# A change to a kernel

A Trainium2 kernel in Tile. Each change is traced through the code before it is run; then its result is given, and at the end why.

## The inputs

From the reference program:

~~~python
D_MODEL = 1024
BATCH = 1
SEQ = 1024
DEPTH = 2
GRID_W = 64
CTX_LEN = 256
HEAD_DIM = 64
ROPE_THETA = 10000.0
NORM_EPS = 1e-6
NEG_INF = -1e30
GLA_HEADS = 4
GLA_DK = 32
GLA_DV = 64
GLA_RANK = 16
GLA_NORMALIZER = 16.0
GLA_CHUNK = 64
GLA_W = GLA_HEADS * GLA_DV
SWA_HEADS = 8
SWA_KV_HEADS = 2
SWA_GROUP = SWA_HEADS // SWA_KV_HEADS
SWA_WINDOW = 128
SWA_BLOCK = 128
SWA_W = SWA_HEADS * HEAD_DIM
RWKV_HEADS = 4
RWKV_N = 64
RWKV_W = RWKV_HEADS * RWKV_N
RWKV_W_RANK = 64
RWKV_A_RANK = 64
RWKV_G_RANK = 128
RWKV_GN_EPS = 64e-5
MIX_W = GLA_W + SWA_W + RWKV_W
D_FF = -(-8 * D_MODEL // (3 * 256)) * 256
GLA_SIZES = (GLA_HEADS * GLA_DK, GLA_HEADS * GLA_DK, GLA_W, GLA_W, GLA_RANK, GLA_RANK)
SWA_SIZES = (SWA_W, SWA_KV_HEADS * HEAD_DIM, SWA_KV_HEADS * HEAD_DIM)
RWKV_SIZES = (RWKV_W, RWKV_W, RWKV_W, RWKV_W_RANK, RWKV_W_RANK, RWKV_A_RANK, RWKV_A_RANK, RWKV_G_RANK)
GLA_COLS = sum(GLA_SIZES)
SWA_COLS = sum(SWA_SIZES)
RWKV_COLS = sum(RWKV_SIZES)
def setup_inputs(seed: int = 0) -> dict:
    key = jax.random.key(seed)
    ks = iter(jax.random.split(key, 40))
    nrm = lambda shape, scale: scale * jax.random.normal(next(ks), shape, jnp.float32)
    L, D = DEPTH, D_MODEL
    shift_base = jnp.array([0.25, 0.5, 0.25], jnp.float32)[None, :, None]
    return {
        'x': nrm((BATCH, SEQ, D), 1.0),
        'c': nrm((BATCH, D), 1.0),
        'ctx': nrm((BATCH, CTX_LEN, D), 1.0),
        'c_ctx': nrm((D,), 1.0),
        'ada_w': nrm((L, D, 6 * D), 0.5 * D ** -0.5),
        'ada_b': nrm((L, 6 * D), 0.02),
        'norm_mix_g': 1.0 + nrm((L, D), 0.05),
        'norm_ffn_g': 1.0 + nrm((L, D), 0.05),
        'w_in': nrm((L, D, IN_COLS), D ** -0.5),
        'w_out': nrm((L, MIX_W, D), MIX_W ** -0.5),
        'gla_decay_w': nrm((L, 2, GLA_RANK, GLA_HEADS * GLA_DK), GLA_RANK ** -0.5),
        'gla_decay_b': nrm((L, 2, GLA_HEADS * GLA_DK), 0.1),
        'gla_norm_g': 1.0 + nrm((L, GLA_DV), 0.05),
        'swa_sink': nrm((L, SWA_HEADS), 0.5),
        'rwkv_shift_w': shift_base + nrm((L, 3, RWKV_COLS), 0.05),
        'rwkv_w0': -1.0 + nrm((L, 2, RWKV_W), 0.5),
        'rwkv_w2': nrm((L, 2, RWKV_W_RANK, RWKV_W), RWKV_W_RANK ** -0.5),
        'rwkv_a0': nrm((L, 2, RWKV_W), 0.1),
        'rwkv_a2': nrm((L, 2, RWKV_A_RANK, RWKV_W), RWKV_A_RANK ** -0.5),
        'rwkv_g2': nrm((L, RWKV_G_RANK, RWKV_W), RWKV_G_RANK ** -0.5),
        'rwkv_k_k': 0.85 + nrm((L, RWKV_W), 0.05),
        'rwkv_k_a': 1.0 + nrm((L, RWKV_W), 0.05),
        'rwkv_r_k': nrm((L, RWKV_HEADS, RWKV_N), 0.1),
        'rwkv_ln_g': 1.0 + nrm((L, RWKV_W), 0.05),
        'rwkv_ln_b': nrm((L, RWKV_W), 0.02),
        'ffn_w_gate': nrm((L, D, D_FF), D ** -0.5),
        'ffn_w_up': nrm((L, D, D_FF), D ** -0.5),
        'ffn_w_down': nrm((L, D_FF, D), D_FF ** -0.5),
        'final_norm_g': 1.0 + nrm((D,), 0.05),
    }
def setup_inputs(seed=0):
    import zlib
    import numpy as np
    out = dict(_drawn_inputs(seed))
    spreads = {}
    factors = {'norm_mix_g': 3.116,
     'gla_decay_b': 8.0,
     'gla_norm_g': 8.0,
     'swa_sink': 64.0,
     'rwkv_w2': 2.917,
     'rwkv_a0': 8.0,
     'rwkv_k_k': 53.413,
     'rwkv_k_a': 5.455,
     'rwkv_ln_g': 8.0,
     'rwkv_ln_b': 45.977,
     'norm_ffn_g': 6.187}
    for name, (base, spread) in spreads.items():
        noise = np.random.default_rng([zlib.crc32(name.encode()), seed]).standard_normal(out[name].shape)
        drawn = base * np.exp(spread * noise) if base else spread * noise
        out[name] = __import__('jax').numpy.asarray(drawn.astype(out[name].dtype))
    for name, factor in factors.items():
        out[name] = (out[name] * factor).astype(out[name].dtype)
    return out
~~~

## The kernel

This version passes the check below. Parts that the changes do not touch are left out, as marked.

~~~python
import math
from contextlib import ExitStack, nullcontext
import numpy as np
import concourse.bass as bass
import concourse.tile as tile
from concourse import mybir
from concourse._compat import with_exitstack
F32 = mybir.dt.float32
F32R = mybir.dt.float32r
U8 = mybir.dt.uint8
I32 = mybir.dt.int32
BF16 = mybir.dt.bfloat16
# ... lines 13 to 15 left out
PSUM = bass.MemoryType.PSUM
# ... lines 17 to 27 left out
P = 128
# ... lines 29 to 32 left out
T = SEQ + CTX
DEPTH = 2
DFF = 2816
NF = DFF // P
NT = T // P
NCOL = 22
GROUPS = [(0, 256), (256, 512), (768, 512)]
NC = T // 64
SIG = [1, 0, 9, 8, 7, 6, 5, 4, 3, 2]
SIGC = [c for t in SIG for c in (2 * t + 1, 2 * t)]
# ... lines 43 to 119 left out
def block_kernel(ctx: ExitStack, tc: tile.TileContext, a):
    nc = tc.nc
    V, S, G, SY = nc.vector, nc.scalar, nc.gpsimd, nc.sync
    class Tensor:
        t = 0.0
        def matmul(self, out, lhsT, rhs, **kw):
            n, k, m = math.prod(rhs.shape[1:]), lhsT.shape[0], math.prod(lhsT.shape[1:])
            if rhs.dtype == F32:
                self.t += n * 1.06 if k <= 32 else n * 0.9 if k == m == 64 else max(130.0 if m <= 64 else 215.0, n * 1.67)
            else:
                self.t += n / 2.4
            return nc.tensor.matmul(out, lhsT, rhs, **kw)
        def transpose(self, *args):
            self.t += 108.0
            return nc.tensor.transpose(*args)
    TE = Tensor()
# ... lines 136 to 144 left out
    def pool_of(name, bufs=1, side="left", space=None):
        kw = dict(space=space) if space is not None else dict(side=side)
        return tc.tile_pool(name=name, bufs=bufs, reuse_waits="tile", **kw) if space is not DRAM else \
# ... lines 148 to 172 left out
    Dall = [keep.tile([P, 4, NC], F32, name=f"Dall{l}") for l in range(DEPTH)]
# ... lines 174 to 179 left out
    cs = keep.tile([P, KD, 2], F32, name="cs")
    S.activation(cs.rearrange("p k s -> p s k"), cin, AF.Silu)
    def wide(pool):
        c32 = pool.tile([P, KD, 32], F32, name="c32")
        G.memset(c32, 0.0)
        G.tensor_copy(c32[:, :, 0:2], cs)
# ... lines 186 to 206 left out
    def ada_beside(l, r, buf, bank, alone):
# ... lines 208 to 210 left out
        for j in range(8):
            c0 = r * 2048 + j * 256
            for k in range(KD):
# ... lines 214 to 216 left out
                for s in range(2):
                    c = cs[:, k, s:s + 1]
# ... lines 219 to 234 left out
            S.copy(sb[j // 2 * 32:j // 2 * 32 + 32, j % 2 * 256:j % 2 * 256 + 256], ps[0:32, 0:256])
# ... lines 236 to 252 left out
    def ada_late(l, wpool, pool, pp, at):
# ... lines 254 to 284 left out
        at["ada", 0] = TE.t
    class Norm:
        def __init__(self, x, pool, pp, tag, bufs=1, own=None, apart=False, direct=None):
# ... lines 288 to 305 left out
        def sums(self, sq, n, first, last):
            for i in range(n // P):
                TE.matmul(self.st[:, i:i + 1], sq[:, i * P:(i + 1) * P], ones, start=(first and i == 0),
                          stop=(last and i == n // P - 1), skip_group_check=True)
        def rstd(self, g0, n):
# ... lines 311 to 318 left out
            rb = self.bank("ps_rb")
            for i in range(m):
                TE.matmul(rb[:, i * P:(i + 1) * P], r[:, i:i + 1].to_broadcast([P, P]), eye)
            return rb
        def modulated(self, l, w_, g0, n, h):
            rb = self.rstd(g0, n)
            s = 1 if g0 < CTX else 0
            for k in range(KD):
                t = self.pool.tile([P, 512], F32, name="nt", tag="tmp", bufs=5)
                B = mods[:, l, s, w_ * 24 + k:w_ * 24 + k + 1]
                V.scalar_tensor_tensor(t[:, :n], self.x(g0, n)[:, k], Am[:, l, w_, s, k:k + 1], rb[:, :n],
# ... lines 330 to 338 left out
    def split(dst, src):
        S.copy(dst[:, 0], src)
        V.tensor_tensor(dst[:, 1], src, dst[:, 0].bitcast(F32), ALU.subtract)
    def weight(pool, src, bufs=3, raws=2, cut=0):
# ... lines 343 to 370 left out
    d_ab = dram.tile([P, 4, NC, 4, 64], F32, name="d_ab")
# ... lines 372 to 376 left out
    d_gD = dram.tile([P, 2, NC], F32, name="d_gD")
# ... lines 378 to 383 left out
    def in_rwkv(l, h, wpool, pool, bpool, cpool, pp, first):
        lo = bpool.tile([P, 256], F32, name="lora")
        SY.dma_start(lo, a["lora"][l, :, 1024:1280])
# ... lines 387 to 400 left out
        def conv(*names):
# ... lines 402 to 408 left out
            for g0, n in GROUPS if first is None else GROUPS[::-1]:
                for nm, hl, rw in zip(names, hls, rws):
# ... lines 411 to 416 left out
                    S.copy(rw[:, g0 + o:g0 + o + n], ps[:, :n])
# ... lines 418 to 466 left out
        for nm in COLS[:9]:
# ... lines 468 to 472 left out
            elif nm == "lg":
# ... lines 474 to 476 left out
                for j in range(2):
                    for o, t0, n in out_pieces:
                        ps = aux("ps_gt")
                        TE.matmul(ps[:, :n], lo[:, j * P:(j + 1) * P], y[:, o:o + n])
                        gt = tmp("gt")
                        S.copy(gt[:, :n], ps[:, :n])
# ... lines 483 to 514 left out
    def tokens_of(aux, tmp, y, t0, n, dst):
# ... lines 516 to 519 left out
        S.copy(vt[:, :n], pt[:, :n])
        SY.dma_start(dst[:, t0 // P:(t0 + n) // P, :], vt[:, :n].rearrange("p (i c) -> p i c", c=P))
    def in_rest(l, h, cols, wpool, pool, own, ypool, pp, spawn):
# ... lines 523 to 526 left out
        def drain(nm, g0, n, ps):
            y = ypool.tile([P, 512], F32, name="in", bufs=2) if nm in ("gl", "gq", "gk") else tmp("in")
            scale = {"gq": 32.0 ** -0.5, "sq": 0.125}.get(nm[:2])
            if scale is None:
                S.copy(y[:, :n], ps[:, :n])
# ... lines 532 to 549 left out
            else:
# ... lines 551 to 562 left out
                S.copy(hl_[0][:, :n], y[:, :n])
# ... lines 564 to 625 left out
    def known(at, keys):
        def when():
            ts = [at.get(k) for k in keys if k[1] >= 0]
            return None if None in ts else max(ts, default=0)
        return when
    class Weave:
# ... lines 632 to 637 left out
        def run(self, manual=True, stay=()):
            with tc.manual_schedule(engines={mybir.EngineType.PE}) if manual else nullcontext():
                while any(j[0] not in stay for j in self.jobs):
                    best = None
                    for j in self.jobs:
                        if j[2] is not None:
                            t = j[2]()
                            if t is None:
                                continue
                            j[1], j[2] = max(j[1], t), None
                        if best is None or max(j[1], TE.t) < max(best[1], TE.t):
# ... lines 649 to 651 left out
                    if self.share:
                        self.recent = [v for v in self.recent if v[0] > t0 - 3400]
                        if sum(v[1] for v in self.recent) < self.share:
                            best = next((j for j in self.jobs if j[0] == self.filler and j[2] is None and j[1] <= t0), best)
# ... lines 656 to 669 left out
    def mixers(ctx_, l, t_first, ins, h, wpool, dpool):
# ... lines 671 to 674 left out
        with pool_of("dr") as ypool, pool_of("fin") as fpool, tc.tile_pool(name="mxp", bufs=1, space=PSUM, reuse_waits="tile") as pp:
# ... lines 676 to 691 left out
    def gla_states(d, t, kt, vt, St, gD, ps_of, into, n=2):
        out = []
        for i, c in enumerate(((0, 1) if d == 0 else (1, 0))[:n]):
            ps = ps_of("ps_gu")[:, 0:64]
            cs = slice(c * 64, c * 64 + 64)
            for hs, vs in HS:
                TE.matmul(ps[hs], kt[cs, hs], vt[cs, vs])
            new = into(i)
            V.scalar_tensor_tensor(new, St, gD[:, d, 2 * t + c:2 * t + c + 1], ps, ALU.mult, ALU.add)
            out.append(new)
            St = new
        return out
    def gla_backward(pool, keep_, ps_of, spawn):
        gD = keep_.tile([P, 2, NC], F32, name="gD")
# ... lines 706 to 726 left out
    def gla_mixer(l, t_first, mh, back, pool, late, pp, spawn):
        gD, Sb = back
        mgr = load_const(pool, "mgr").rearrange("p (d n) -> p d n", d=2)
        one = lambda name: pp.tile([P, 256], F32, name=name, tag="o", bufs=4)
        own = pool.tile([P, 4], F32, name="own")
        V.tensor_reduce(own, eye.rearrange("p (h j) -> p h j", h=4), AX.X, ALU.add)
        at = {}
        after = lambda *keys: known(at, keys)
# ... lines 735 to 744 left out
        def forward():
# ... lines 746 to 750 left out
            for t in range(NT):
# ... lines 752 to 765 left out
                if t >= t_first:
                    yield 3500
                    pa = pp.tile([P, 2, 256], F32, name="ps_ga", tag="o", bufs=4)
                    at_s = [late.tile([P, 4, 64], F32, name=f"at{d}", bufs=3 - d) for d in range(2)]
                    for d in range(2):
                        pd = pa[:, d].rearrange("p (h n) -> p h n", h=4)
                        for c in range(2):
                            cs = slice(c * 64, c * 64 + 64)
                            TE.matmul(pd[cs], qk[:, 2 * d + 1, cs], b["q"][d][:, :, cs])
# ... lines 775 to 778 left out
                    b["at"] = at_s[0]
                at["o" if t < t_first else "f", t] = TE.t + 2800
                yield 1500
        def outputs():
            for t in range(t_first, NT):
# ... lines 784 to 787 left out
                for c in range(2):
                    cs = slice(c * 64, c * 64 + 64)
                    for h_, (hs, vs) in enumerate(HS):
                        TE.matmul(po[cs, vs], b["q"][0][:, h_, cs], b["Sf"][c], start=(h_ == 0), stop=False,
                                  skip_group_check=True)
                        TE.matmul(po[cs, vs], b["q"][1][:, h_, cs], Sb[:, t, c], start=False, stop=False,
                                  skip_group_check=True)
                    for h_, (hs, vs) in enumerate(HS):
                        TE.matmul(po[cs, vs], b["at"][cs, h_, :], vt[cs, vs], start=False, stop=(h_ == 3),
                                  skip_group_check=True)
                at["o", t] = TE.t
                o = late.tile([P, 4, 64], F32, name="g_o", bufs=2)
                S.copy(o, po.rearrange("p (h v) -> p h v", h=4))
# ... lines 801 to 803 left out
                V.tensor_reduce(ss, sq, AX.X, ALU.add)
                V.tensor_scalar(ss, ss, 1.0 / 64, EPS, ALU.mult, ALU.add)
                rs = rsqrt(late, ss, "g_rs")
                V.tensor_tensor(o, o, rs.unsqueeze(2).to_broadcast([P, 4, 64]), ALU.mult)
                spawn(gated(t, o, gg), 2)
        def gated(t, o, gg):
# ... lines 810 to 814 left out
            m, cs = column(mh, t)
            S.copy(m[:, 0:2, 0, cs], gg)
            G.tensor_tensor(m[:, 0:2, 1, cs], gg, m[:, 0:2, 0, cs].bitcast(F32), ALU.subtract)
        for rank, gen in enumerate((outputs(), forward())):
            spawn(gen, 3 + rank)
    def swa_load(l, t_first, pool, dpool):
# ... lines 821 to 826 left out
        for i, m in ((0, 4), (4, 4), (8, 2)):
            raw = dpool.tile([P, 4, P], F32, name="sv_raw", tag="tmp", bufs=5)[:, :m]
            SY.dma_start(raw, d_sv[:, i:i + m])
            for kv in range(2):
                src, dst = raw[:, :, kv * 64:kv * 64 + 64], sv[:, kv, i:i + m]
                S.copy(dst[:, :, 0], src)
# ... lines 833 to 851 left out
    def swa_mixer(l, t_first, mh, loaded, pools, pp, spawn):
# ... lines 853 to 855 left out
        at = {}
        after = lambda *keys: known(at, keys)
# ... lines 858 to 860 left out
        def soft():
            yield 1000
            for i, (b, kv, j) in enumerate(items):
# ... lines 864 to 892 left out
                V.tensor_reduce(m_, psf[:, :nk * P], AX.X, ALU.max)
# ... lines 894 to 902 left out
                at["e", i] = TE.t + 2500
                at["p", i] = TE.t + 4500
        def turn():
            for i, (b, kv, j) in enumerate(items):
# ... lines 907 to 922 left out
                at["t", i] = TE.t + 1800
                if j == 3:
                    for c in range(4):
                        at["w", i - c] = TE.t
        def values():
            o_ = None
            for i, (b, kv, j) in enumerate(items):
# ... lines 930 to 935 left out
                    TE.matmul(po, sv[:, kv, t].rearrange("p a n -> p (a n)"), pT[:, 0, c], start=(c == 0), stop=False,
                              skip_group_check=True)
                    TE.matmul(po[0:64], sv[:, kv, t, 0], pT[:, 1, c], start=False, stop=(c == len(keys) - 1),
                              skip_group_check=True)
                at["v", i] = TE.t
                if kv == 0:
                    o_ = late.tile([P, 4, P], F32, name="ot", bufs=1)
                    ol = late.tile([P, 4, P], F32, name="ol")
                rows = slice(kv * 64, kv * 64 + 64)
                S.copy(ol[rows], po[64:128])
                S.copy(o_[rows], po[0:64])
                if kv == 1:
                    G.tensor_tensor(o_, o_, ol, ALU.add)
                    pt = pp.tile([P, 4, P], F32, name="ps_rt", tag="t", bufs=3)
                    TE.transpose(pt[0:8, 0, :], mxs[b][:, 3], eye)
                    rt = late.tile([8, P], F32, name="rt", bufs=1)
                    S.copy(rt, pt[0:8, 0, :])
                    yield 800
                    rb = pp.tile([P, 4, P], F32, name="ps_rb", tag="t", bufs=3)
                    for h_ in range(8):
                        TE.matmul(rb[h_ // 4 * 64:h_ // 4 * 64 + 64, h_ % 4, :],
                                  eye[0:8, h_:h_ + 1].to_broadcast([8, 64]), rt)
                    V.tensor_tensor(o_, o_, rb, ALU.mult)
                    m, cs = column(mh, b)
                    S.copy(m[:, 2:6, 0, cs], o_)
                    G.tensor_tensor(m[:, 2:6, 1, cs], o_, m[:, 2:6, 0, cs].bitcast(F32), ALU.subtract)
        for rank, gen in enumerate((values(), turn())):
            spawn(gen, rank)
        spawn(soft(), 6)
        return mxs, after, at
    def rwkv_mixer(l, t_first, pool, fpool, pp, spawn):
        new = lambda shape, name: pp.tile(shape, F32, name=name, tag="g", bufs=3)
        sc_ = lambda name: pp.tile([P, 4, P], F32, name=name, tag="sc", bufs=2)
        H = [slice(0, 64), slice(64, 128)]
        mgr = load_const(pool, "mgr").rearrange("p (d n) -> p d n", d=2)
        eye32 = load_const(pool, "eye32")
        lev1 = pool.tile([P, 128], U8, name="lev1")
        lev2 = pool.tile([P, 2, 2, 2, 128], U8, name="lev2")
        for i in range(5):
            lf = pool.tile([P, 2, 64], F32, name="lf")
            o = CO["lev"][0] + i * 256
            SY.dma_start(lf, a["cst"][:, o:o + 256].rearrange("p (d n) -> p d n", d=2)[:, :, 0:64])
            if i == 0:
                V.tensor_copy(lev1, lf.rearrange("p d n -> p (d n)"))
            for p in range(2) if i else ():
                V.tensor_copy(lev2[:, (i - 1) % 2, p, p if i < 3 else 1 - p], lf.rearrange("p d n -> p (d n)"))
        SBD = pool.tile([P, 4, P], F32, name="SBD")
        V.memset(SBD, 0.0)
        R = pool.tile([P, 4, P], F32, name="Rbd")
        U = pool.tile([P, 4, P], F32, name="Ubd")
        Vbd = [pool.tile([P, 4, P], F32, name=f"Vbd{i}") for i in range(2)]
        XF = [pool.tile([P, 4, P], F32, name=f"XF{i}") for i in range(2)]
        for t_ in (R, U, *Vbd, *XF):
            G.memset(t_, 0.0)
        done = [set(), set()]
        f2 = lambda ap: ap.rearrange("p u n -> p (u n)")
        at = {}
        after = lambda *keys: known(at, keys)
        batch = [{} for _ in range(NC + 1)]
        def gram(AK, w_, dst):
            V = FIRST[0]
            ps = new([P, 4, P], "ps_g")
            for u in range(4):
                for hs in H:
                    TE.matmul(ps[hs, u, :], AK[hs, u, w_, :], AK[hs, u, 0:2, :].rearrange("p s n -> p (s n)"))
            V.tensor_tensor(dst.rearrange("p (d q) n -> p d q n", d=2), ps.rearrange("p (d q) n -> p d q n", d=2),
                            mgr.unsqueeze(2).to_broadcast([P, 2, 2, P]), ALU.mult)
        blocks = [(u, slice(r, r + 32), slice(r % 64, r % 64 + 32)) for u in range(4) for r in (0, 32, 64, 96)]
        def load(i):
            b, cc = batch[i], (i, SIGC[i])
            AK = pool.tile([P, 4, 4, 64], F32, name="AK", bufs=4)
            for d in range(2):
                SY.dma_start(AK[:, 2 * d:2 * d + 2], d_ab[:, 2 * d:2 * d + 2, cc[d]])
            Dt = pool.tile([P, 4], F32, name="Dt", bufs=4)
            for d in range(2):
                G.tensor_copy(Dt[:, 2 * d:2 * d + 2].unsqueeze(2), Dall[l][:, 2 * d:2 * d + 2, cc[d]:cc[d] + 1])
            b.update(cc=cc, AK=AK, Dt=Dt)
        X2 = pool.tile([P, 2, 4, 32], F32, name="X2")
        XT2 = pool.tile([P, 2, 4, 32], F32, name="XT2")
        f3 = lambda ap: ap.rearrange("p h u n -> p (h u n)")
# ... lines 1016 to 1025 stand in the diff
                        load(i + 1)
                    X, XT = X2[:, p], XT2[:, p]
                    G.tensor_copy(X, eye32.unsqueeze(1).to_broadcast([P, 4, 32]))
                    young["LQ"] = LQ = pool.tile([P, 4, P], F32, name="LQ", bufs=3)
                    gram(young["AK"], 3, LQ)
                    ld = pool.tile([P, 4, 32], F32, name="ld")
                    for r in range(0, 128, 32):
                        S.copy(ld[r:r + 32], LQ[r:r + 32, :, r % 64:r % 64 + 32])
                    V.copy_predicated(f2(X), lev1, f2(ld))
# ... lines 1035 to 1041 stand in the diff
                        src = d_v[c % 2 * 64:c % 2 * 64 + 64, c // 2, :]
                        SY.dma_start(VU[0:64, d * 256:(d + 1) * 256], src)
                        s4 = src.rearrange("s (q h n) -> s q h n", q=2, h=2)
                        for hp in range(2):
                            SY.dma_start(vb[H[hp], 2 * d:2 * d + 2, H[hp]], s4[:, :, hp, :])
                    Ke = pool.tile([P, 4, P], F32, name="Ke")
                    G.tensor_tensor(Ke, AK[:, :, 2:4, :].rearrange("p u w n -> p u (w n)"),
                                    Dt.unsqueeze(2).to_broadcast([P, 4, P]), ALU.mult)
                    old["MP"] = MP = pool.tile([P, 4, P], F32, name="MP", bufs=2)
                    gram(AK, 2, MP)
# ... lines 1052 to 1103 stand in the diff
            for i in range(NC):
                yield after(("b", i), ("s", i - 1))
                b = batch[i]
                cc, Dt, AK, KT, LQ, MP, X, VU, vb = (
                    b[n] for n in ("cc", "Dt", "AK", "KT", "LQ", "MP", "X", "VU", "vb"))
                tmp = pool.tile([P, 4, 64], F32, name="tmp", bufs=2)
                for hs in H:
                    G.tensor_tensor(tmp[hs], SBD[hs, :, hs], Dt[hs].unsqueeze(2).to_broadcast([64, 4, 64]),
                                    ALU.mult)
                pr_ = sc_("ps_r")
                for u in range(4):
                    TE.matmul(pr_[:, u, :], MP[:, u, :], vb[:, u, :], start=(u == 0), stop=False,
                              skip_group_check=True)
                for u in range(4):
                    TE.matmul(pr_[:, u, :], AK[:, u, 0:2, :].rearrange("p s n -> p (s n)"), SBD[:, u, :],
                              start=False, stop=False, skip_group_check=True)
                V.tensor_copy(R[H[0], :, H[0]], pr_[H[0], :, H[0]])
                S.copy(R[H[1], :, H[1]], pr_[H[0], :, H[1]])
                yield 1200
                for u in range(4):
                    TE.matmul(pr_[:, u, :], X[:, u, :], R[:, u, :], start=False, stop=False, skip_group_check=True)
                V.tensor_copy(VU[H[1], :], f2(pr_[H[0]]))
                for hs in H:
                    S.copy(U[hs, :, hs], pr_[H[0], :, hs])
                yield 1500
                ps = sc_("ps_s")
                for u in range(4):
                    TE.matmul(ps[:, u, :], KT[:, u, :], VU[:, u * P:(u + 1) * P])
                for hs in H:
                    V.tensor_tensor(SBD[hs, :, hs], ps[hs, :, hs], tmp[hs], ALU.add)
                at["s", i] = TE.t + 1100
                for u in range(4):
                    TE.matmul(pr_[:, u, :], LQ[:, u, :], U[:, u, :], start=False, stop=(u == 3),
                              skip_group_check=True)
                for d in range(2):
                    c = cc[d]
                    if c >= 2 * t_first:
                        o, po = ow[H[c % 2], c // 2, :], f2(pr_[H[1], 2 * d:2 * d + 2, :])
                        if c in done[1 - d]:
                            V.tensor_tensor(o, po, o, ALU.add)
                        else:
                            S.copy(o, po)
                    done[d].add(c)
        def finish(t):
            bg = fpool.tile([P, 4, P], F32, name="bg", bufs=1)
            SY.dma_start(bg, d_bg[:, :, t * P:(t + 1) * P])
            o = ow[:, t, :].rearrange("p (h v) -> p h v", h=4)
            st = fpool.tile([P, 4, 6], F32, name="st", bufs=2)
            ag = fpool.tile([P, 4, 2], F32, name="ag", bufs=2)
            for h_ in range(4):
                V.bn_stats(st[:, h_, :], o[:, h_, :])
                V.bn_aggr(ag[:, h_, :], st[:, h_, :])
            va = fpool.tile([P, 4], F32, name="va", bufs=2)
            V.tensor_scalar(va.unsqueeze(2), ag[:, :, 1:2], GN_EPS, None, ALU.add)
            rs = rsqrt(fpool, va, "rw_rs")
            y = fpool.tile([P, 4, 64], F32, name="fy")
            for h_ in range(4):
                V.tensor_scalar(y[:, h_, :], o[:, h_, :], ag[:, h_, 0:1], rs[:, h_:h_ + 1], ALU.subtract, ALU.mult)
            yield 9000
            pt = new([P, 2, P], "ps_f")
            for j in range(2):
                TE.transpose(pt[:, j, :], y[:, 2 * j:2 * j + 2, :].rearrange("p h v -> p (h v)"), eye)
            z = fpool.tile([P, 2, P], F32, name="z")
            for j in range(2):
                S.activation(z[:, j, :], pt[:, j, :], AF.Identity, bias=pc(l, "lnb", j), scale=pc(l, "lng", j))
            G.tensor_tensor(z, z, bg[:, 0:2, :], ALU.add)
            G.tensor_tensor(z, z, bg[:, 2:4, :], ALU.mult)
            SY.dma_start(d_mix[l][:, 6:8, t * P:(t + 1) * P], z)
        def finish_all():
            last = sorted((max(2 * t + 1, SIGC.index(2 * t), SIGC.index(2 * t + 1)), t) for t in range(t_first, NT))
            for i, t in last:
                yield after(("s", i))
                yield from finish(t)
        for rank, gen in ((0, scan()), (1, prep()), (3, finish_all())):
            spawn(gen, rank, LEAD[l])
        return after(("s", NC - 1))
    def out_weight(l, o, wpool, hpool=None):
        raw = wpool.tile([P, KD, P], F32, name="w_raw", bufs=2)
        SY.dma_start(raw, a["w_out"][l, o])
        hl = (hpool or wpool).tile([P, 2, 6, P], F32R, name="w_hl", bufs=2)
        split(hl, raw[:, 2:8])
        return raw, hl
    def out_start(l, t_first, mh, wpool, groups, first, sums, after, at):
# ... lines 1187 to 1244 left out
    def ffn_tokens(l, xb, rb, act, h):
        g0, n = GROUPS[-1]
        h[g0] = act.tile([P, KD, 2, n], F32R, name=f"f{g0}", tag=f"act{g0}")
        for k in range(KD):
            V.scalar_tensor_tensor(xb[:, k], xb[:, k], Am[:, l, 1, 0, k:k + 1], rb, ALU.mult, ALU.mult)
# ... lines 1250 to 1267 left out
    def ffn_up(l, h, xb, fw, dpool, tpool, qpool, pp, pn, groups, beside, ahead):
        raws = 4 if last else 2
# ... lines 1270 to 1282 left out
        def quad_blocks(w, f):
            r0, r1 = raw_of(w[l, f]), raw_of(w[l, f + 1])
            A11, A12, A21, A22 = r0[:, 0:4], r0[:, 4:8], r1[:, 0:4], r1[:, 4:8]
            def of(src):
                hl = block()
                split(hl, src)
                return hl
            def sum_(x_, y_, op):
                t = fw.tile([P, 4, P], F32, name="S", bufs=4)
                V.tensor_tensor(t, x_, y_, op)
                return t
            yield of(A11)
# ... lines 1295 to 1297 left out
            yield of(s4)
            yield of(s2)
            yield of(s1)
            s3 = sum_(A11, A21, ALU.subtract)
            yield of(s3)
            yield of(A12)
            yield of(A22)
            if not last:
                yield of(A21)
# ... lines 1307 to 1314 left out
        def take():
            while len(ready) < 4:
                b = next(source, None)
                if b is None:
                    break
# ... lines 1320 to 1324 left out
        sums = None
        for f in range(2):
# ... lines 1327 to 1334 left out
            for i, (g0, n) in enumerate(groups):
                for j in range(2 if f == 0 and i == 0 and not last else 0):
# ... lines 1337 to 1361 left out
        def quad(up):
            pa, pc_ = bank(), bank()
            px = None
            if not last:
# ... lines 1366 to 1370 left out
            if px is not None:
                part(x0, w, c0, True, False)
            s1 = tile_()
            S.copy(s1, pa)
            part(pc_, take(), B22, True, False)
            s3 = tile_()
            S.copy(s3, pc_)
# ... lines 1378 to 1391 left out
            if px is not None:
# ... lines 1393 to 1399 left out
            if px is not None:
# ... lines 1401 to 1404 left out
        def finish_(src, up, i):
            if up is None:
# ... lines 1407 to 1501 left out
    with ExitStack() as e1:
# ... lines 1503 to 1505 left out
        with pool_of("x0", side="right") as xpool, pool_of("ad0", side="right") as apool, \
                tc.tile_pool(name="st0", bufs=1, space=PSUM, reuse_waits="tile") as pp:
# ... lines 1508 to 1526 left out
    for l in range(DEPTH):
        last = l == DEPTH - 1
        groups = [g for g in GROUPS if not (last and g[0] < CTX)]
        right = ExitStack()
        loaded = mixers(right, *rest)
        with ExitStack() as e1:
# ... lines 1533 to 1537 left out
            with pool_of("swb", side="right") as early, pool_of("swa", side="right") as pool, \
                    pool_of("swl", side="right") as late, \
                    tc.tile_pool(name="swp", bufs=1, space=PSUM, reuse_waits="tile") as pp:
# ... lines 1541 to 1557 left out
            with pool_of("gla", side="right") as pool, \
                    pool_of("gll", side="right") as late, \
                    tc.tile_pool(name="glp", bufs=1, space=PSUM, reuse_waits="tile") as pp:
# ... lines 1561 to 1568 left out
            with tc.tile_pool(name="fn", bufs=1, space=PSUM, reuse_waits="tile") as pn:
                ef = ExitStack()
                pp = ef.enter_context(tc.tile_pool(name="fp", bufs=1, space=PSUM, side="right", reuse_waits="tile"))
# ... lines 1572 to 1581 left out
                with pool_of("ft", side="right") as tpool, pool_of("fq", side="right") as qpool:
                    bank = lambda: pp.tile([P, 512], F32, name="ps_ada", tag="gu", bufs=6)
                    def first_ada():
                        for r in range(2 if not last else 0):
# ... lines 1586 to 1592 left out
                with pool_of(f"y{l + 1}", side="right") as xpool:
                    x = xpool.tile([P, KD, T], F32, name="x")
                    with pool_of("fg", side="right") as pool:
                        n2 = Norm(lambda g0, n: x[:, :, g0:g0 + n], dpool, pn, "n", 2, npool, 2, 256 if last else None)
                        def later_ada():
                            if not last:
                                buf = pool.tile([P, 6, 512], F32, name="ada")
                                yield from ada_beside(l + 1, 2, buf, bank, False)
                        ends = [(768, 512)] + ([(512, 256), (256, 256)] if last else [(256, 512), (0, 256)])
                        h = {}
                        def then(g0, n):
                            if not last:
                                start_in(l + 1, n2, act, h, g0, n)
                                return
                            rb = n2.rstd(g0, n)
                            rs = dpool.tile([P, 512], F32, name="rs", tag="tmp", bufs=5)[:, :n]
                            S.copy(rs, rb[:, :n])
                            xs = x[:, :, g0:g0 + n]
                            for k in range(KD):
                                S.activation(xs[:, k], xs[:, k], AF.Copy, scale=pc(0, "fin", k))
                                (G if k in PO[g0] else V).tensor_tensor(xs[:, k], xs[:, k], rs, ALU.mult)
# ... lines 1614 to 1618 left out
                        if not last:
# ... lines 1620 to 1624 left out
                        if last:
                            en.close()
            eb.close()
            if not last:
# ... lines 1629 to 1688 left out
~~~

## The check

Each version is built for the chip and then run in the instruction-level simulator with its race detector on. The run must end, and the outputs must be finite and agree with the reference within bounds. A version can fail by a data race, a semaphore race, a deadlock, NaN or inf, wrong values, a read of memory that it has not written, or a refusal by the build. The simulator fills memory that was never written with NaN and refuses most reads of bytes that still belong to an earlier tile. Tile gives a tile its slot at its first write; tiles of one tag take their slots in the order in which the code first writes them, while other ready work may be reordered; a deadlock over slots is found when the kernel is built.

## Change 1, to the kernel above

~~~diff
--- before.py
+++ after.py
@@ -1016,10 +1016,13 @@
         def prep():
             V, S, G = FIRST
             load(0)
-            for i in range(NC + 1):
+            ab = [(h, v, d) for v in range(2) for d in range(2) for h in (0, 64)]
+            of = lambda h, d: (h, h + 32) if d == 0 else (h + 32, h)
+            last = None
+            for i in range(NC + 2):
                 yield after(("s", i - 3))
                 p = i % 2
-                young, old = batch[i] if i < NC else None, batch[i - 1] if i else None
+                young, old = batch[i] if i < NC else None, batch[i - 1] if 0 < i <= NC else None
                 hv = slice(0, 2) if i < NC and i else slice(p, p + 1) if old is None else slice(1 - p, 2 - p)
                 if young is not None:
                     if i + 1 < NC:
@@ -1035,7 +1038,7 @@
                     V.transpose(f2(XT), f2(X))
                 if old is not None:
                     cc, Dt, AK = (old[n] for n in ("cc", "Dt", "AK"))
-                    old["VU"] = VU = pool.tile([P, 512], F32, name="VU", bufs=3)
+                    old["VU"] = VU = pool.tile([P, 512], F32, name="VU", bufs=2)
                     old["vb"] = vb = Vbd[p]
                     for d in range(2):
                         c = cc[d]
@@ -1052,52 +1055,61 @@
                 yield 3400 if young is not None else 0
                 both = [(h, b["LQ"]) for h, b in ((p, young), (1 - p, old)) if b is not None]
                 for step in range(2):
-                    py = new([P, 2, 4, 32], "ps_y")
+                    if step and not both:
+                        break
+                    py = new([P, 10, 32], "ps_y")
                     for h, LQ in both:
                         for u, rs, cs in blocks:
-                            TE.matmul(py[rs, h, u, :], LQ[rs, u, cs], XT2[rs, h, u, :])
-                    y = pool.tile([P, 2, 4, 32], F32, name="y", bufs=2)
-                    S.copy(y[:, hv], py[:, hv])
+                            TE.matmul(py[rs, 4 * h + u, :], LQ[rs, u, cs], XT2[rs, h, u, :])
+                    lo, hi = (4 * hv.start, 4 * hv.stop) if both else (8, 8)
+                    if last is not None:
+                        hi, ob = 10, last
+                        for h, v, d in ab:
+                            ra, rb = of(h, d)
+                            TE.matmul(py[rb:rb + 32, 8 + v, :],
+                                      ob["LQ"][ra:ra + 32, 2 * d + v, rb % 64:rb % 64 + 32], XO[ra:ra + 32, 1, 2 * d + v])
+                    y = pool.tile([P, 10, 32], F32, name="y", bufs=2)
+                    for o, e in [(lo, hi)] if hi < 9 or lo == 8 or hv.stop == 2 else [(lo, 4), (8, 10)]:
+                        S.copy(y[:, o:e], py[:, o:e])
                     yield 1000
-                    pz = new([P, 2, 4, 32], "ps_w")
+                    pz = new([P, 10, 32], "ps_w")
                     for h, LQ in both:
                         for u, rs, cs in blocks:
-                            TE.matmul(pz[rs, h, u, :], y[rs, h, u, :], X2[rs, h, u, :])
+                            TE.matmul(pz[rs, 4 * h + u, :], y[rs, 4 * h + u, :], X2[rs, h, u, :])
+                    if last is not None:
+                        for h, v, d in ab:
+                            ra, rb = of(h, d)
+                            TE.matmul(pz[ra:ra + 32, 8 + v, :], y[rb:rb + 32, 8 + v, :], XO[rb:rb + 32, 0, 2 * d + v])
+                        for h in (0, 64):
+                            for d in range(2):
+                                ra, rb = of(h, d)
+                                (V.tensor_copy if d == 0 else S.copy)(
+                                    last["X"][ra:ra + 32, 2 * d:2 * d + 2, rb % 64:rb % 64 + 32], pz[ra:ra + 32, 8:10])
+                        at["b", i - 2] = TE.t + 900
+                        last = None
+                    if not both:
+                        break
+                    pz = pz[:, 0:8].rearrange("p (h u) n -> p h u n", h=2)
                     V.copy_predicated(f3(X2[:, hv]), lev2[:, step, p, hv].rearrange("p h n -> p (h n)"), f3(pz[:, hv]))
                     V.transpose(f3(XT2[:, hv]), f3(X2[:, hv]))
                     yield 1200
                 if old is None:
                     continue
-                X, XT, LQ, xf = X2[:, 1 - p], XT2[:, 1 - p], old["LQ"], XF[p]
+                X, xf = X2[:, 1 - p], XF[p]
+                XO = pool.tile([P, 2, 4, 32], F32, name="XO")
+                S.copy(XO[:, 0], X)
+                S.copy(XO[:, 1], XT2[:, 1 - p])
+                last = old
+                old["X"] = xf
                 for r in (0, 32, 64, 96):
                     (V if r < 64 else G).tensor_tensor(
                         xf[r:r + 32, :, r % 64:r % 64 + 32], X[r:r + 32],
                         eye32[r:r + 32].unsqueeze(1).to_broadcast([32, 4, 32]), ALU.subtract)
-                ab = [(h, v, d) for v in range(2) for d in range(2) for h in (0, 64)]
-                py = new([P, 2, 32], "ps_y6")
-                for h, v, d in ab:
-                    ra, rb = (h, h + 32) if d == 0 else (h + 32, h)
-                    TE.matmul(py[rb:rb + 32, v, :], LQ[ra:ra + 32, 2 * d + v, rb % 64:rb % 64 + 32],
-                              XT[ra:ra + 32, 2 * d + v, :])
-                y = pool.tile([P, 2, 32], F32, name="y6")
-                S.copy(y, py)
                 pt = new([P, 4, P], "ps_kt")
                 for u in range(4):
                     TE.transpose(pt[:, u, :], Ke[:, u, :], eye)
                 old["KT"] = KT = pool.tile([P, 4, P], F32, name="KT", bufs=2)
                 S.copy(KT, pt)
-                yield 300
-                pz = new([P, 2, 32], "ps_w6")
-                for h, v, d in ab:
-                    ra, rb = (h, h + 32) if d == 0 else (h + 32, h)
-                    TE.matmul(pz[ra:ra + 32, v, :], y[rb:rb + 32, v, :], X[rb:rb + 32, 2 * d + v, :])
-                for h in (0, 64):
-                    for d in range(2):
-                        ra, rb = (h, h + 32) if d == 0 else (h + 32, h)
-                        (V.tensor_copy if d == 0 else S.copy)(
-                            xf[ra:ra + 32, 2 * d:2 * d + 2, rb % 64:rb % 64 + 32], pz[ra:ra + 32])
-                old["X"] = xf
-                at["b", i - 1] = TE.t + 900
         ow = fpool.tile([P, NT, 256], F32, name="ow")
         def scan():
             V, S, G = FIRST
~~~

### Trace

**1. The hunks.**
- Hunk 1: `ab` and a new helper `of` move to the top of `prep`. `last = None` is added. The loop runs to `NC + 2`, and `old` is None at i = NC+1.
- Hunk 2: SBUF tag `VU` goes from `bufs=3` to `bufs=2`.
- Hunk 3a: `py`, `pz` (PSUM tag "g", 3 slots) and `y` (SBUF, 2 slots) become [P,10,32]. Columns 8:10 carry the off-diagonal step of batch `last`. That step writes `last["X"]` and sets `at["b", i-2]`.
- Hunk 3b: a new tile `XO` [P,2,4,32] with the pool's default slot count copies `X2` and `XT2` of `old`. `old["X"] = xf` is set early.
- Hunk 3c: the `ps_y6`/`y6`/`ps_w6` block, `yield 300` and `at["b", i-1]` are removed.

**2. Loop indices.** With T = 1280, NC = 20, so i runs 0..21.
- i=0: young only, `hv` = slice(0,1), `last` None.
- i=1: both batches, `last` still None. It becomes batch 0 at the end of the trip.
- i=2: step 0 handles batch 0 and sets `at["b",0]`.
- i=20: young None, old = batch 19, p=0, `hv` = slice(1,2), `last` = batch 18.
- i=21: neither batch, `both` empty, `last` = batch 19, which sets `at["b",19]` and breaks.

All 20 keys are set.

**3. Copy ranges of `S.copy(y[:, o:e], py[:, o:e])`.**
- i=0: (0,4), which is what was written.
- i=1, and step 1 of any middle trip: (0,8).
- i=2..19 step 0: hi=10, `hv.stop == 2`, so (0,10).
- i=20 step 0: (4,10), with h = 1-p = 1 written in 4:8.
- i=21: (8,10).

For each v, `rb` takes 32 and 96 (d=0) and 0 and 64 (d=1). All 128 partitions of columns 8 and 9 are therefore written, and the same holds for `ra` in `pz`. No unwritten PSUM is read. The tile is 10·32·4 = 1280 B, inside a 2 KiB bank.

**4. PSUM bits and row tiles.**
- Each matmul is a single write, so clearing bits loses no partial sum.
- The Trainium skill, "PSUM — Partial Sum Buffer", warns that two TensorE writes from different row tiles into one bank × quadrant collide.
- In the old code `ps_y6` was a tile of its own. Output quadrant `rb` always came from row tile `ra`, one fixed pairing.
- Now `py` quadrant 32 is written from row 32 (`blocks`, `rs` to `rs`) and also from row 0 (`ab`, h=0, d=0: `py[32:64, 8]` from `LQ[0:32]`).
- In issue order, the u=3 block at r=32 is followed by r=64 and r=96, then by the first `ab` matmul. Row tiles 32 and 0 thus write bank × quadrant 1 three instructions apart, with only queue order between them.
- `pz` has the same pattern: `pz[0:32, 8]` comes from row 32, after the u=3, r=0 block from row 0.

This is a PSUM bank conflict candidate, met only once the kernel is built and run.

**5. `XO`, one slot.** The write at the end of trip i waits for the `py` and `pz` matmuls of trip i step 0, which read the previous `XO`. Those are earlier in program order. The name `XO` is bound at the end of i=1, before its first read at i=2. The copies take `X2[:, 1-p]` before trip i+1 overwrites that half, and Tile tracks that dependency. This closes.

**6. What `scan` now waits for.** Scan k needs `("b", k)`, now set in prep trip k+2 step 0 instead of at the end of trip k+1. Everything that trip k+2 traces before that point comes before scan k in program order. Trip i is gated on `("s", i-3)`, so on entering trip i the scans up to i-3 are traced; scan i-2 cannot be, because `("b", i-2)` is not yet set.

**7. Slots held in trip i before `at["b", i-2]`.**
- `VU` (2 slots): trip i allocates for batch i-1. Batch i-2 is live and batch i-3 was consumed at the `ps_s` matmul, before `at["s"]`. Two suffice.
- `MP` (2): the same count, read at the start of the scan.
- `KT` (2): allocated at the end of trip i for batch i-1, with batch i-2 live. It fits.
- `LQ` (3): trip i allocates batch i and needs the slot of batch i-3. Scan i-3 sets `at["s"]` and then reads `LQ` in its last matmuls, with no `yield` between them, so those reads are traced first. It fits.
- `AK` (4): `load(i + 1)` makes batches i+1, i, i-1 and i-2 live, and batch i-3 was read early in scan i-3. Exactly four. `Dt` has the same count.

No pool tag is oversubscribed.

**8. The fixed pairs `Vbd` and `XF`.**
- Trip i writes `Vbd[p]` for batch i-1, so batch k uses `Vbd[(k+1)%2]`. Batch i-2 uses the other buffer, and batch i-3 has been read.
- `XF[p]` gets its diagonal at the end of trip i for batch i-1. Its previous owner, batch i-3, has been scanned.
- The off-diagonal write in trip i goes to batch i-2's buffer, `XF[1-p]`, whose previous owner was batch i-4.

No value is overwritten before use.

**9. PSUM tag "g", 3 slots, shared with `finish`.** The order within a trip is gram, gram, `py`, `pz`, `py`, `pz`, `pt`. Each tile is evacuated by ScalarE or VectorE soon after it is written. `pz` now has three kinds of readers: V copies, S copies and `copy_predicated`. Tile serialises same-bank accesses of two engines within a tile. The old `ps_w6` also had V and S readers. None of these readers depends on a later TensorE instruction, so no cycle follows from the printed lines.

**10. Operands.**
- `lhsT` and `rhs` start on the same partition: `ra` for `py`, `rb` for `pz`.
- `XO[..., 1, ...]` is XT and `XO[..., 0, ...]` is X, matching the removed block.
- `pz[:, 0:8]` rearranged and flattened by `f3` is contiguous for both slice widths.
- GpSimd touches no PSUM. The engines bound to `FIRST` are defined in lines left out.
- `ob["LQ"]` of batch i-2 is live, as in step 7.

**11. Space.** `VU` drops 2048 B, `y` grows by 2·256 B, `XO` adds 1024 B and `y6` drops 256 B. The net is 768 B less.

**12. Weighing.** Indices, written ranges, slot counts and space all close, and the arithmetic matches the removed block. The one open point is step 4. Matmuls from different row tiles now write the same quadrant of one PSUM tile, close together in the queue, and no printed line puts a wait between them. The earlier separate tiles `ps_y6` and `ps_w6` kept each quadrant on one row tile. The first occurrence is at i=2, step 0. The forecast is a PSUM bank conflict reported as a data race, with a pass as the alternative if these writes are treated as ordered.

Verdict before the run: it fails with a data race (chance of passing: 42 in 100).

### Result

The version failed with a data race.

~~~text
PsumBankConflict: PSUM bank conflict (core 0): PE WRITE(ps_y_2497) and the earlier PE WRITE(ps_y_2497) both use PSUM bank 4, partitions 32-63, and nothing orders them: the earlier instruction is PE instruction #1276 and engine PE is only synchronized with PE instructions through #1218. PSUM collision: two Tensor Engine matmuls from different row tiles (stationary operands at SBUF partitions 32 and 0, tiling mode 32x32) write the same PSUM bank quadrant (partitions 32-63 and 32-63) without ordering. The PE array runs different row tiles of one tiling mode concurrently; on trn2 this is NRT error 1004 (PSUM_COLLISION) at 4 or more fp32 columns per matmul and silently wrong sums at 1-2 columns.
Prior Instruction I-2527 :  PE Matmult out=[dt.float32@ps_y_2497_set+10464:[[320, 32], [1, 32]]] in=[dt.float32@XT2_1828_set+8416:[[256, 32], [1, 32]], dt.float32@LQ_2166_set+16800:[[512, 32], [1, 32]]] start_tensor_calc=True stop_tensor_calc=True tile_size=(32, 32) tile_position=(32, 32) 
Current Instruction I-2530 :  PE Matmult out=[dt.float32@ps_y_2497_set+10496:[[320, 32], [1, 32]]] in=[dt.float32@XO_2386_set+128:[[256, 32], [1, 32]], dt.float32@LQ_2002_set+32:[[512, 32], [1, 32]]] start_tensor_calc=True stop_tensor_calc=True tile_size=(32, 32) tile_position=(0, 32) 
~~~

## Trying a fix

Step 4 found this fault. I-2527 writes ps_y_2497 partitions 32-63 at tile position (32, 32), I-2530 at (0, 32), in bank 4. The repair has to keep one row tile per quadrant; separate off-diagonal tiles for `py` and, likewise, `pz` do this without a stall.

~~~diff
--- before.py
+++ after.py
@@ -1058,32 +1058,34 @@
                     if step and not both:
                         break
-                    py = new([P, 10, 32], "ps_y")
+                    py = new([P, 8, 32], "ps_y") if both else None
                     for h, LQ in both:
                         for u, rs, cs in blocks:
                             TE.matmul(py[rs, 4 * h + u, :], LQ[rs, u, cs], XT2[rs, h, u, :])
-                    lo, hi = (4 * hv.start, 4 * hv.stop) if both else (8, 8)
+                    y = pool.tile([P, 10, 32], F32, name="y", bufs=2)
+                    if both:
+                        lo, hi = 4 * hv.start, 4 * hv.stop
+                        S.copy(y[:, lo:hi], py[:, lo:hi])
                     if last is not None:
-                        hi, ob = 10, last
+                        ob, px = last, new([P, 2, 32], "ps_y6")
                         for h, v, d in ab:
                             ra, rb = of(h, d)
-                            TE.matmul(py[rb:rb + 32, 8 + v, :],
+                            TE.matmul(px[rb:rb + 32, v, :],
                                       ob["LQ"][ra:ra + 32, 2 * d + v, rb % 64:rb % 64 + 32], XO[ra:ra + 32, 1, 2 * d + v])
-                    y = pool.tile([P, 10, 32], F32, name="y", bufs=2)
-                    for o, e in [(lo, hi)] if hi < 9 or lo == 8 or hv.stop == 2 else [(lo, 4), (8, 10)]:
-                        S.copy(y[:, o:e], py[:, o:e])
+                        S.copy(y[:, 8:10], px)
                     yield 1000
-                    pz = new([P, 10, 32], "ps_w")
+                    pz = new([P, 8, 32], "ps_w") if both else None
                     for h, LQ in both:
                         for u, rs, cs in blocks:
                             TE.matmul(pz[rs, 4 * h + u, :], y[rs, 4 * h + u, :], X2[rs, h, u, :])
                     if last is not None:
+                        px = new([P, 2, 32], "ps_w6")
                         for h, v, d in ab:
                             ra, rb = of(h, d)
-                            TE.matmul(pz[ra:ra + 32, 8 + v, :], y[rb:rb + 32, 8 + v, :], XO[rb:rb + 32, 0, 2 * d + v])
+                            TE.matmul(px[ra:ra + 32, v, :], y[rb:rb + 32, 8 + v, :], XO[rb:rb + 32, 0, 2 * d + v])
                         for h in (0, 64):
                             for d in range(2):
                                 ra, rb = of(h, d)
                                 (V.tensor_copy if d == 0 else S.copy)(
-                                    last["X"][ra:ra + 32, 2 * d:2 * d + 2, rb % 64:rb % 64 + 32], pz[ra:ra + 32, 8:10])
+                                    last["X"][ra:ra + 32, 2 * d:2 * d + 2, rb % 64:rb % 64 + 32], px[ra:ra + 32])
                         at["b", i - 2] = TE.t + 900
                         last = None
~~~

Each PSUM tile then has one row tile per output quadrant, and a reused slot waits for its readers. Tag "g" keeps three slots but receives two more tiles in step 0; the evacuations of `ps_y` and `ps_y6` precede the fourth allocation, and no evacuation needs a later matmul, so no deadlock should follow. At i=21 the only PSUM tiles created are the small ones. SBUF size is unchanged. The remaining risk is a fault in the two-trip pipeline that the collision hid. Chance of passing: 86 in 100.

The patched version passed the check.

The run confirms that the pairing in `px` and the smaller `py` and `pz` passes, though the patched version was not run on a chip. The patch cures the fault and keeps the two-trip pipeline. It gives up the joint copy of block and off-diagonal columns from `py` to `y`. "without a stall" is false as a promise: a fourth tile of tag "g" waits when all three slots are still held. "has to keep one row tile per quadrant" is too strict: a wait between the writes of the two row tiles would also remove the conflict. The `pz` hunk was not tested alone.

## Why change 1 failed

The rule comes from the Trainium skill, "PSUM — Partial Sum Buffer": TensorE writes from different row tiles of one tiling mode into one bank × quadrant can collide when no wait orders them, here on disjoint columns. With 32 columns per matmul, a chip would raise error 1004 when the two overlap (not run). Before the change, `ps_y6` and `ps_w6` were tiles of their own, and live PSUM tiles take separate banks.

The trace in hindsight. Step 4 decided it: it named the quadrant, the two row tiles and a distance of three instructions, as reported. The result settles step 12's doubt: queue order across row tiles does not count as ordering. I-2527 writes column 7, so h=1 came last and p=0; i=2 is likely but not named. The `pz` conflict was not reached, and the patched version lacks it. Steps 5 and 11 took one slot for `XO` and `y6`, though the line creating that pool is left out. Steps 9 and 10 rested on `FIRST`, also left out.

To carry over. When outputs of row-tiled matmuls, such as these 32×32 ones, share one PSUM tile, list for each output quadrant the start partition of the stationary operand. Two different row tiles of one tiling mode that write one bank × quadrant with only queue order between them can collide even on disjoint columns, so give them separate tiles, or put a wait or an explicit drain between them.
